# A change to a kernel

A Trainium2 kernel in raw Bass. Each change is traced through the code before it is run; then its result is given, and at the end why.

## The inputs

From the reference program:

~~~python
D_MODEL = 1024
BATCH = 1
SEQ = 256
DEPTH = 1
MEM_LEN = 256
NSA_HEAD_DIM = 64
NSA_WIDTH = D_MODEL // 2
NSA_HEADS = NSA_WIDTH // NSA_HEAD_DIM
NSA_KV_GROUPS = 2
NSA_Q_PER_KV = NSA_HEADS // NSA_KV_GROUPS
CMP_BLOCK = 32
CMP_STRIDE = 16
CMP_HIDDEN = 2 * NSA_HEAD_DIM
SLC_BLOCK = 64
SLC_TOPN = 16
SLC_QBLOCK = 64
WIN = 512
WIN_QBLOCK = 128
FORCE_SCORE = 1e4
HG_DK = 128
HG_DV = HG_DK
HG_HEADS = (D_MODEL - NSA_WIDTH) // HG_DK
HG_CHUNK = 64
XA_HEADS = 4
XA_HEAD_DIM = D_MODEL // XA_HEADS
PEER_HEADS = 8
PEER_NKEYS = 128
PEER_N_EXPERTS = PEER_NKEYS * PEER_NKEYS
PEER_DKEY = 128
PEER_TOPK = 16
PEER_TOKEN_BLOCK = 128
IN_SPLITS = (NSA_WIDTH,) + (NSA_KV_GROUPS * NSA_HEAD_DIM,) * 6 + (NSA_HEADS * 3,) + (HG_HEADS * HG_DK, HG_HEADS * HG_DK, HG_HEADS * HG_DV, HG_HEADS * HG_DV)
IN_COLS = sum(IN_SPLITS)
LN_EPS = 1e-5
NEG_INF = -1e30
DEEPNORM_ALPHA = (2.0 * DEPTH) ** 0.25
DEEPNORM_BETA = (8.0 * DEPTH) ** -0.25
_drawn_inputs = setup_inputs
def setup_inputs(seed: int = 0) -> dict:
    key = jax.random.key(seed)
    ks = jax.random.split(key, 18)
    def nrm(k, shape, scale):
        return jax.random.normal(k, shape, jnp.float32) * scale
    D = D_MODEL
    return {
        'x': nrm(ks[0], (BATCH, SEQ, D), 1.0),
        'mem': nrm(ks[1], (BATCH, MEM_LEN, D), 1.0),
        'w_in': nrm(ks[2], (DEPTH, D, IN_COLS), D ** -0.5),
        'cmp_pos': nrm(ks[3], (DEPTH, 2, CMP_BLOCK, NSA_HEAD_DIM), 0.1),
        'cmp_w1': nrm(ks[4], (DEPTH, 2, CMP_BLOCK * NSA_HEAD_DIM, CMP_HIDDEN), (CMP_BLOCK * NSA_HEAD_DIM) ** -0.5),
        'cmp_w2': nrm(ks[5], (DEPTH, 2, CMP_HIDDEN, NSA_HEAD_DIM), CMP_HIDDEN ** -0.5),
        'hgrn_lb_logits': nrm(ks[6], (DEPTH + 1, HG_HEADS, HG_DK), 0.5),
        'hgrn_norm_w': 1.0 + nrm(ks[7], (DEPTH, HG_HEADS, HG_DV), 0.02),
        'w_out': nrm(ks[8], (DEPTH, D, D), D ** -0.5 * DEEPNORM_BETA),
        'xa_wq': nrm(ks[9], (DEPTH, D, D), D ** -0.5),
        'xa_wkv': nrm(ks[10], (DEPTH, D, 2 * D), D ** -0.5),
        'xa_wo': nrm(ks[11], (DEPTH, D, D), D ** -0.5 * DEEPNORM_BETA),
        'peer_wq': nrm(ks[12], (DEPTH, D, PEER_HEADS * PEER_DKEY), D ** -0.5),
        'peer_subkeys': nrm(ks[13], (DEPTH, PEER_HEADS, 2, PEER_NKEYS, PEER_DKEY // 2), (PEER_DKEY // 2) ** -0.5),
        'peer_down': nrm(ks[14], (DEPTH, PEER_N_EXPERTS, D), D ** -0.5),
        'peer_up': nrm(ks[15], (DEPTH, PEER_N_EXPERTS, D), DEEPNORM_BETA),
        'ln_g': 1.0 + nrm(ks[16], (DEPTH, 3, D), 0.02),
        'ln_b': nrm(ks[17], (DEPTH, 3, D), 0.02),
    }
def setup_inputs(seed=0):
    import zlib
    import numpy as np
    out = dict(_drawn_inputs(seed))
    spreads = {}
    factors = {'hgrn_norm_w': 3.239}
    for name, (base, spread) in spreads.items():
        noise = np.random.default_rng([zlib.crc32(name.encode()), seed]).standard_normal(out[name].shape)
        drawn = base * np.exp(spread * noise) if base else spread * noise
        out[name] = jnp.asarray(drawn.astype(out[name].dtype))
    for name, factor in factors.items():
        out[name] = (out[name] * factor).astype(out[name].dtype)
    return out
~~~

## The kernel

This version passes the check below. Parts that the changes do not touch are left out, as marked.

~~~python
import numpy as np
import concourse.bass as bass
import concourse.mybir as mybir
FP32 = mybir.dt.float32
F32R = mybir.dt.float32r
BF16 = mybir.dt.bfloat16
F16 = mybir.dt.float16
U32 = mybir.dt.uint32
U16 = mybir.dt.uint16
ACT = mybir.ActivationFunctionType
ALU = mybir.AluOpType
AX = mybir.AxisListType
P = 128
D = 1024
S = 256
NT = S // P
KD = D // P
HD = 64
NH = 8
G = 2
REP = NH // G
CB, CS = 32, 16
NC = (S - CB) // CS + 1
HH = 4
XH = 4
PH = 8
TOPK = 16
NK = 128
E_TILES = NK * NK // P
ALPHA = 2.0 ** 0.25
EPS = 1e-5
VG = 2 * P + 3 * NH
RUNS = [("kc", "T", 0, 1), ("vc", "T", 0, 1), ("ks", "T", 0, 1), ("kw", "T", 0, 1), ("q", "T", 0, 4),
        ("vg", "R", 0, 1), ("hq", "T", 0, HH), ("hf", "T", 0, HH), ("hv", "R", 0, 1), ("hg", "R", 0, 1),
        ("mk", "T", 0, KD), ("mv", "R", 0, 1), ("wo", "R", 0, 2), ("mv", "R", 1, 1), ("xq", "T", 0, KD),
        ("xo", "R", 0, 2), ("pq", "R", 0, 2)]
OUTPUT_TILES = {"wo": [(0, 0), (0, 2), (1, 0), (0, 4), (0, 6), (1, 2), (1, 4), (1, 6)],
                "xo": [(0, 0), (1, 0), (0, 2), (0, 4), (0, 6), (1, 2), (1, 4), (1, 6)]}
JOINT, CROSS_JOINT = 3, 6
def plan():
    tiles, at, use = [], {}, 0
    for name, kind, i0, count in RUNS:
        at.setdefault(name, len(tiles))
        for i in range(i0, i0 + count):
            if kind == "T":
                tiles.append((name, kind, i, 0, KD, P, True, True, use))
                use += 1
            elif name in OUTPUT_TILES:
                for half, k in OUTPUT_TILES[name] if i == 0 else ():
                    tiles.append((name, kind, half, k, 2, 512, k == 0, k + 2 == KD, use + half * NT))
                use += NT
            else:
                cols = VG if name == "vg" else 512
                per = D // cols
                k = 0
                while k < KD:
                    m = min(per, KD - k)
                    tiles.append((name, kind, i, k, m, cols, k == 0, k + m == KD, use))
                    k += m
                use += NT
    return tiles, at, use
TILES, AT, USES = plan()
N1 = len(TILES)
DEPTH = 4
EARLY = 8
FIRST, WARM = 2, 28
LAST = 8
RING = 6
GATE_SCALE = 2.0 ** 15
HALF = E_TILES // 2
TOK = 8
SPAN, SETS = P // PH, 2
APART = SPAN * SETS
SD = S - APART
GROUPS = SD // TOK
VECTOR_READS = ("wo", "xo")
def consumers():
    count, out = 0, []
    for name, kind, i, k0, m, cols, first, last, use in TILES:
        if first:
            if name in VECTOR_READS:
                for t in range(NT):
                    out.append((1, 2 * i + t + 1 if name == "wo" else 4 + i + 2 * t + 1))
                continue
            if name == "pq":
                for t in range(NT):
                    out.append((0, count + i + 2 * t + 1))
                continue
            for _ in range(1 if kind == "T" else NT):
                count += 1
                out.append((0, count))
    return out
TAKEN = consumers()
def banks():
    where = []
    for name, kind, i, k0, m, cols, first, last, use in TILES:
        if first:
            for t in range(1 if kind == "T" else NT):
                home = {("wo", 0): 2, ("wo", 1): 4, ("xo", 1): 4, ("pq", 1): 4}.get((name, i))
                where.append((use + t) % 2 if home is None else home + t)
    before = [max((v for v in range(u) if where[v] == where[u]), default=None) for u in range(len(where))]
    return where, before
BANK, BEFORE = banks()
FIRST_HALVES = [n for n, (name, *_, last, use) in enumerate(TILES) if name in VECTOR_READS and last]
HALF_TAKEN = [n for n, (name, kind, *_, last, use) in enumerate(TILES) if name in ("hg", "mv") and last]
UNITS = []
for pair in range(REP // 2):
    UNITS += [(b, pair, t) for b in range(2) for t in range(NT)] + [(2, pair, 0)]
XU = len(UNITS)
def order():
    out = []
    n = 0
    def gemm(k):
        nonlocal n
        for _ in range(k):
            out.append(("gemm", n))
            if AT["hf"] <= n < AT["hf"] + HH:
                out.append(("decay", n - AT["hf"]))
            n += 1
    def bare(k):
        nonlocal n
        for _ in range(k):
            out.append(("bare", n))
            if AT["hf"] <= n < AT["hf"] + HH:
                out.append(("decay", n - AT["hf"]))
            n += 1
    gemm(AT["vg"])
    out.append(("blocks", 0))
    gemm(AT["hq"] - n)
    out += [("hidden", 0), ("scores", 0)]
    gemm(1)
    out.append(("gelu", 0))
    gemm(1)
    last = XU - 1
    for u in range(last + 1):
        out.append(("weigh", u))
        if u < 2:
            gemm(1)
        else:
            out.append(("feed_lo", n - 1))
        bare(1)
        if u >= 2:
            out.append(("level", (u - 2, 0)))
        out.append(("turn_probs", u))
        if u < last:
            out.append(("scores", u + 1))
        if u == 0:
            out.append(("compressed", 0))
        out.append(("feed_lo", n - 1))
        if u in (6, 7):
            out.append(("silu", u - 6))
        bare(1)
        assert u != 1 or n == AT["hv"]
        if u == 0:
            out.append(("feed_lo", n - 1))
        if u >= 2:
            out.append(("level", (u - 2, 1)))
        out.append(("values", u))
        if UNITS[u][0] == 2:
            out.append(("gather", UNITS[u][1]))
    out.append(("feed_lo", n - 1))
    gemm(1)
    out += [("level", (8, 0)), ("read_out", 0)]
    gemm(1)
    out += [("read_out", 1), ("rms", 0), ("rms", 1)]
    gemm(AT["wo"] + 2 - n)
    out += [("turn", 0), ("turn", 1), ("turn_lo", 0), ("turn_lo", 1)]
    gemm(KD - JOINT - 2)
    joint = range(n, n + JOINT)
    n += JOINT
    out += [("joint", joint[0]), ("norm", (0, 0))] + [("feed", m) for m in joint] + [("feed_lo", m) for m in joint[:2]]
    late = range(n, n + 4)
    n += 4
    out += [("bare", late[0]), ("turn", 2), ("norm", (0, 1)), ("bare", late[1]), ("feed_lo", joint[2]), ("bare", late[2]),
            ("turn", 3), ("turn_lo", 2), ("feed_lo", late[0]), ("turn_lo", 3), ("bare", late[3])]
    out += [("feed_lo", m) for m in late[1:]]
    assert n == AT["xq"]
    gemm(AT["xq"] - n)
    for stage in range(XH + 2):
        first = n
        bare(1)
        if 0 <= stage - 1 < XH:
            out.append(("cross_weigh", stage - 1))
        bare(1 if stage < XH else 0)
        out += [("feed_lo", m) for m in range(first, n)]
        out += [(what, stage - lag) for lag, what in ((2, "cross_values"), (1, "cross_probs"), (0, "cross_scores"))
                if 0 <= stage - lag < XH]
    assert n == AT["pq"] - CROSS_JOINT
    joint = range(n, n + CROSS_JOINT)
    n += CROSS_JOINT
    out += [("part", (m, 0)) for m in joint]
    out += [("feed", m) for m in joint[:4]] + [("feed_lo", m) for m in joint[:4]] + [("norm", (1, 0))]
    out += [("part", (m, 1)) for m in joint[:4]]
    out += [("turn", 4), ("half", 1), ("turn_lo", 4)] + [("part", (m, 1)) for m in joint[4:]]
    out += [("feed", m) for m in joint[4:]] + [("feed_lo", m) for m in joint[4:]]
    query = range(n, n + KD)
    n += KD
    assert n == N1
    out += [("feed", query[0]), ("moments", (1, 1)), ("feed", query[1]), ("feed_lo", query[0]), ("scale", (1, 1, 0)),
            ("feed_lo", query[1]), ("scale", (1, 1, 1))]
    out += [("feed", m) for m in query[2:4]] + [("feed_lo", m) for m in query[2:4]]
    out += [("part", (m, 0)) for m in query[:6]] + [("query", (0, 0)), ("turn", 5), ("turn_lo", 5)]
    out += [("part", (m, 0)) for m in query[6:]] + [("query", (1, 0))]
    out += [("part", (m, 1)) for m in query[:4]] + [("query", (0, 1)), ("turn_query", (0, 0)), ("part", (query[4], 1)),
            ("turn_query", (0, 1)), ("feed", query[4]), ("part", (query[5], 1)), ("route", 0), ("feed", query[5]),
            ("part", (query[6], 1)), ("route", 1), ("part", (query[7], 1)), ("query", (1, 1)), ("turn_query", (1, 0)),
            ("feed", query[6]), ("feed", query[7]), ("route", 2)]
    return out
ORDER = order()
DOWN, UP = N1, N1 + E_TILES
ALL = N1 + 2 * E_TILES
POOL_FROM, POOL_TO = N1, N1 + 34
DECODE = 8
WIDE = list(range(36, E_TILES))
DOT_AT = ([44 + 2 * q for q in range(11)] + [67 + 4 * q for q in range(13)]
          + [E_TILES + 61 + 2 * q for q in range(8)])
RAISE_AT = [E_TILES + 5 + 7 * q // 2 for q in range(SPAN)] + [E_TILES + 80 + 2 * q for q in range(SPAN)]
COEF_AT = [DOT_AT[SPAN * i + SPAN - 1] + 3 for i in range(SETS)]
SPLIT_AT = [E_TILES + 82, E_TILES + 114]
X_USE = [0] * SPAN + [1] * 8 + [2] * 8
X_AT, WEIGHTS_AT = E_TILES + 57, 50
USE = sorted([(at, "product", q) for q, at in enumerate(DOT_AT)] + [(at, "raise", q) for q, at in enumerate(RAISE_AT)])
TURN = {(what, q): r for r, (at, what, q) in enumerate(USE)}
GATHER_AHEAD = 5
ROWS = 3
WIDE_CHUNKS, SWITCH = 6, 60
FOLDED = E_TILES - LAST
FOLD_ORDER = (2, 3, 4, 5, 0, 1, 6, 7)
ROTATE = 32
GELU_LAG, SUM_LAG = 3, 2
def down_bank(j):
    return j % 2 if j < ROTATE else (j - ROTATE) % 6
def gelu_order():
    out = []
    for j in range(E_TILES + GELU_LAG):
        if j - GELU_LAG in WIDE:
            out.append(j - GELU_LAG)
        if j < E_TILES and j not in WIDE:
            out.append(j)
    assert sorted(out) == list(range(E_TILES))
    return out
GELUS = gelu_order()
H_COUNT = [max(GELUS.index(i) for i in range(j + 1)) + 1 for j in range(E_TILES)]
DOWN_BEFORE = [max((i for i in range(j) if down_bank(i) == down_bank(j)), default=None) for j in range(E_TILES)]
DOWN_LAST = [max(i for i in range(E_TILES) if down_bank(i) == b) for b in range(6)]
DECODE_AT = [22, 24] + [32 + 2 * k for k in range(DECODE - 2)]
DECODED = [(1, 0), (1, 1), (0, 0), (0, 1)]
def slot(n):
    if n < N1:
        return n % EARLY
    if UP + E_TILES - LAST <= n < UP + E_TILES - LAST + EARLY - RING:
        return RING + n - (UP + E_TILES - LAST)
    return (n - N1 + N1 % EARLY - (EARLY - RING if n >= UP + E_TILES - LAST else 0)) % RING
def act_slot(j):
    return j % 4 + (4 if j >= E_TILES - 4 else 0)
def slots():
    held, count, before, arrived = {}, [0] * EARLY, [], []
    for n in range(ALL):
        q = slot(n)
        before.append(held.get(q))
        held[q] = n
        count[q] += 16 if n >= FIRST else 0
        arrived.append(count[q])
    return before, arrived
SLOT_BEFORE, ARRIVED = slots()
def hi_slot(n):
    q = (n - AT["xo"]) % (2 * DEPTH)
    if AT["xo"] <= n < N1 and q >= DEPTH:
        return q
    if UP + E_TILES - LAST <= n < UP + E_TILES - 4:
        return 2 * DEPTH + n % DEPTH
    return n % DEPTH
def hi_slots():
    held, before = {q: AT["xo"] - 1 for q in range(DEPTH, 2 * DEPTH)}, []
    for n in range(ALL):
        before.append(held.get(hi_slot(n)))
        held[hi_slot(n)] = n
    return before
HI_BEFORE = hi_slots()
def apart_work(at):
    out = [("gather", r) for r, (when, what, q) in enumerate(USE) if when == at + GATHER_AHEAD]
    out += [(what, q) for when, what, q in USE if when == at]
    out += [("dot", q) for when, what, q in USE if what == "product" and when == at - 1]
    if at == X_AT:
        out.append(("copy_x", 2))
    if 0 <= at - WEIGHTS_AT < PH:
        out.append(("weights", at - WEIGHTS_AT))
    if at in SPLIT_AT:
        out.append(("split_raised", SPLIT_AT.index(at)))
    if at in COEF_AT:
        out.append(("coef", COEF_AT.index(at)))
    return out
def table_order():
    out = []
    g, turn = 0, None
    for j in range(E_TILES):
        out.append(("down", j))
        if j == 0:
            out += [("turn_query", (1, 1)), ("route", 3)]
        elif j < 3:
            out += [("route", 2 * j + 2), ("route", 2 * j + 3)]
        if j == 30:
            out.append(("softmax", 0))
        if j in DECODE_AT:
            out.append(("decode", DECODE_AT.index(j)))
        out += apart_work(j)
        if j == 44:
            out.append(("index", 0))
        if 0 < g <= GROUPS and turn == j - 1:
            out.append(("apply", g - 1))
        if g < GROUPS and j >= HALF + g * 17 // 8:
            out.append(("gates", g))
            g, turn = g + 1, j
        if j == E_TILES - 3:
            out += [("act", 0), ("act", 1)]
    out += [("act", 2), ("act", 3)]
    for j in range(E_TILES):
        if j == SWITCH - 1:
            out.append(("part", 0))
        out.append(("up", j) if j < E_TILES - LAST else ("last", j))
        while g < 2 * GROUPS and j >= (g - GROUPS) * 43 // 20:
            out.append(("gates", g))
            g += 1
        out += apart_work(E_TILES + j)
        if j + 4 < FOLDED + 2:
            out.append(("act", j + 4))
        if j in (FOLDED - DEPTH, FOLDED - DEPTH + 1):
            first = FOLDED + 2 * (j - FOLDED + DEPTH)
            out += [("late", first), ("late", first + 1)]
        if j == FOLDED - 1:
            out += [("fold", c) for c in FOLD_ORDER] + [("act", FOLDED + 2), ("act", FOLDED + 3)]
            for m in range(FOLDED + 4, E_TILES - 1):
                out += [("late", m), ("act", m)]
            out.append(("act", E_TILES - 1))
        if j == E_TILES - LAST:
            out.append(("late", E_TILES - 1))
    assert g == 2 * GROUPS
    return out
TABLE_ORDER = table_order()
class Steps:
    def __init__(self, engine, semaphore):
        self.engine, self.semaphore, self.count = engine, semaphore, 0
    def __call__(self, instruction):
        instruction.then_inc(self.semaphore, 1)
        self.count += 1
        return self.count
    def wait(self, count=None):
        self.engine.wait_ge(self.semaphore, self.count if count is None else count)
def build(nc, a):
    from contextlib import ExitStack
    ctx = ExitStack()
    with ctx:
        base = -(-nc.sbuf_base // 32) * 32
        place = {"at": base}
        def sb(name, shape, dt=FP32, at=None):
            size = int(np.prod(shape[1:])) * {FP32: 4, F32R: 4, BF16: 2, F16: 2, U32: 4}[dt]
            size = -(-size // 32) * 32
            where = place["at"] if at is None else at
            if at is None:
                place["at"] += size
            return nc.alloc_sbuf_tensor_at(name, shape, dt, offset=where)
        def ps(name, shape, dt=FP32):
            return ctx.enter_context(nc.psum_tensor(name, shape, dt))
        def sem(name):
            return ctx.enter_context(nc.semaphore(name))
        ident = sb("ident", [P, P])
        identb = sb("identb", [P, P], BF16)
        x2 = sb("x2", [P, NT, D])
        B_at = place["at"]
        b_two = sb("b_two", [P, 2, KD, S], F32R)
        b_hi, b_lo = b_two[:, 0], b_two[:, 1]
        hi = [sb(f"hi{i}", [P, D], F32R) for i in range(DEPTH)]
        raw, lo = [], []
        def raw_slot(i):
            at = place["at"]
            raw.append(sb(f"raw{i}", [P, D]))
            lo.append(sb(f"lo{i}", [P, D], F32R, at=at))
        for i in range(RING):
            raw_slot(i)
        R_at = place["at"]
        H = sb("H", [P, E_TILES, SD])
        rows_at = place["at"]
        rows = [sb(f"rows{i}", [P, D]) for i in range(ROWS)]
        late_at = place["at"]
        route_s = sb("route_s", [P, PH * NT, 2 * NK], at=R_at + 108 * 1024)
        place["at"] = R_at + 76 * 1024
        x_apart = [sb(f"x_apart{i}", [P, D], at=R_at + (152, 213, 80)[i] * 512) for i in range(3)]
        X_H = -(-46 * 1024 // (SD * 4))
        unit_w = sb("unit_w", [P, NT, 2, NK])
        unit_m = sb("unit_m", [P, NT, 2, TOPK])
        unit_c = sb("unit_c", [P, NT, TOPK, TOPK])
        unit_v = sb("unit_v", [P, NT, TOPK * TOPK])
        ranked_i = sb("ranked_i", [P, PH * NT, 2, TOPK], U32)
        ranked_f = sb("ranked_f", [P, PH * NT, 2, TOPK, 2], F16)
        picked_p = sb("picked_p", [P, PH * NT * TOPK], U32)
        picked_ab = sb("picked_ab", [P, 2, PH * NT * TOPK], U32)
        picked_f = sb("picked_f", [P, 2, PH * NT * TOPK], F16)
        picked_e = sb("picked_e", [P, 2, PH * NT, TOPK // 2, 2 * TOPK], F16)
        assert place["at"] <= R_at + 108 * 1024
        place["at"] = late_at
        chosen = sb("chosen", [P, 2, PH * NT, TOPK])
        chosen_s = sb("chosen_s", [P, PH * NT, TOPK])
        i1T = sb("i1T", [P, S], F16)
        i2T = sb("i2T", [P, S], F16)
        gT = sb("gT", [P, S])
        g_two = sb("g_two", [P, S // TOK, 2, TOK], F16)
        g_hi, g_lo = g_two[:, :, 0, :], g_two[:, :, 1, :]
        iota16 = sb("iota16", [P, TOPK, 2], F16)
        gate_z = sb("gate_z", [P, PH * NT])
        warm = sb("warm", [P, 8])
        route_at = place["at"]
        place["at"] += 288
        iota = sb("iota", [P, NK, 2], F16)
        one2 = [sb(f"one2_{i}", [P, TOK // 2, NK, 2], F16) for i in range(2)]
        same1 = sb("same1", [P, TOK // 2, HALF, 2], F16)
        one1 = [sb(f"one1_{i}", [P, 2, TOK // 2, HALF, 2], F16) for i in range(2)]
        one1_hi, one1_lo = ([one1[i][:, c] for i in range(2)] for c in range(2))
        act_at = place["at"]
        place["at"] += 2 * SD * 4
        expert = sb("expert", [P, SETS, TOPK], U32)
        dots = sb("dots", [P, SETS, TOPK])
        coefs = sb("coefs", [P, SETS, TOPK])
        expert_tok = sb("expert_tok", [P, PH, TOPK], U32)
        apart_w = sb("apart_w", [P, SETS, TOPK])
        raised_x = [sb(f"raised_x{i}", [P, D], at=at) for i, at in enumerate((B_at + 8192 + 4 * SD * 4, R_at + 36 * 1024))]
        turned_x = sb("turned_x", [P, KD, SD], at=R_at + 48 * 1024)
        part_x = sb("part_x", [P, KD - WIDE_CHUNKS, SD], at=R_at + 44 * 1024)
        raised_hi = [sb(f"raised_hi{i}", [P, D], F32R, at=R_at + (56 + 4 * i) * 1024) for i in range(SETS)]
        raised_lo = [sb(f"raised_lo{i}", [P, D], F32R, at=at)
                     for i, at in enumerate((B_at + 8192 + 4 * SD * 4, R_at + 36 * 1024))]
        of_token = sb("of_token", [P, P + SPAN], at=R_at + 64 * 1024)
        of_token_r = sb("of_token_r", [P, P + SPAN], F32R, at=R_at + 65 * 1024)
        RAISED_H = -(-66 * 1024 // (SD * 4))
        TURNED_H = -(-(48 * 1024 + KD * SD * 4) // (SD * 4))
        assert place["at"] <= nc.sbuf_usable_end, place["at"] - nc.sbuf_usable_end
        ln_last = sb("ln_last", [P, 2, D], at=B_at)
        act_two = [sb(f"act_two{i}", [P, 2, SD], F32R, at=at)
                   for i, at in enumerate((late_at, act_at, B_at + 8192, B_at + 8192 + 2 * SD * 4))]
        place["at"] = R_at + (EARLY - RING) * 4096
        hi_last = [sb(f"hi_last{i}", [P, D], F32R) for i in range(DEPTH)]
        for i in range(4, 8):
            act_two.append(sb(f"act_two{i}", [P, 2, SD], F32R))
        H_REUSED = -(-(place["at"] - R_at) // (SD * 4))
        RAW_REUSED = -(-(EARLY - RING) * 4096 // (SD * 4))
        assert place["at"] <= R_at + 36 * 1024
        place["at"] = R_at
        for i in range(RING, EARLY):
            raw_slot(i)
        o_at = place["at"]
        o_hi = sb("o_hi", [P, KD, S], F32R)
        o_lo = sb("o_lo", [P, KD, S], F32R)
        hi += [sb(f"hi{DEPTH + i}", [P, D], F32R, at=o_at + i * D * 4) for i in range(DEPTH)] + hi_last
        ln_gb = sb("ln_gb", [P, 2, D])
        xk_at = place["at"]
        xk = sb("xk", [P, KD, S])
        xT = sb("xT", [P, KD, S], at=xk_at)
        xq_at = place["at"]
        xq = sb("xq", [P, KD, S])
        memT = sb("memT", [P, KD, S], at=xq_at)
        xv_at = place["at"]
        xv = sb("xv", [P, NT, D])
        hg_t = sb("hg_t", [P, NT, 512], at=xv_at)
        qT = sb("qT", [P, REP, S])
        kT = [sb(f"kT{i}", [P, S]) for i in range(2)]
        vg = sb("vg", [P, NT, VG])
        gate = sb("gate", [P, NT, 3 * NH])
        kv_at = place["at"]
        kvc = sb("kvc", [P, 2, S])
        kcp = sb("kcp", [P, 2, G, S])
        blk = sb("blk", [P, 2, CB // 2, 32])
        pick = sb("pick", [P, 2 * G * NC])
        parts = sb("parts", [P, P])
        place["at"] = max(place["at"], kv_at + 8192)
        x_tok = sb("x_tok", [P, NT, D], at=kv_at)
        w1_at = place["at"]
        w1 = sb("w1", [P, 2, CB // 2, P])
        x1 = sb("x1", [P, NT, D], at=w1_at)
        w2 = sb("w2", [P, 2, HD])
        pos = sb("pos", [P, 2, CB // 2])
        hx = sb("hx", [P, 2 * G * NC])
        hy = sb("hy", [P, 2 * G * NC])
# ... lines 482 to 501 left out
        QF = sb("QF", [P, HH, S])
        KB = sb("KB", [P, HH, S])
# ... lines 504 to 515 left out
        rstd = sb("rstd", [P, NT, HH])
        assert place["at"] <= nc.sbuf_usable_end, place["at"] - nc.sbuf_usable_end
        qryT = sb("qryT", [P, PH, S], at=xk_at)
        subk = sb("subk", [P, PH, 2 * NK], at=kv_at)
        stats2 = sb("stats2", [P, NT, 2, 6], at=route_at)
        mv2 = sb("mv2", [P, NT, 2], at=route_at + 128)
# ... lines 522 to 565 left out
        shifted, gate_exp, gate_ready, index_done, index_out = (
            sem("shifted"), sem("gate_exp"), sem("gate_ready"), sem("index_done"), sem("index_out"))
# ... lines 568 to 578 left out
        one2_back = [sem(f"one2_back{i}") for i in range(2)]
        rows_in = [sem(f"rows_in{i}") for i in range(ROWS)]
        dve_step, silu_ready = sem("dve_step"), sem("silu_ready")
        first_half, third_quarter, half_filled = sem("first_half"), sem("third_quarter"), sem("half_filled")
        block = ctx.enter_context(nc.Block())
        def chunk_bank(c):
            return (psG[0][:], psG[1][:], psS[:, 0:512], psS[:, 512:1024], psT[:, 0:512], psT[:, 512:1024],
                    psO[:, 0:512], psO[:, 512:1024])[c]
        def unit(u):
            b, pair, t = UNITS[u]
            return b, pair, t, REP if b < 2 else G * NT * 2, P * (t + 1) if b < 2 else NC
        TURNED = (1, 2, 4, 6, 8, 10)
        def turned_out(i, b):
            return psG[i][:] if i < 2 else turned_bank(i)[:, b * 512:(b + 1) * 512]
        def turned_bank(i):
            return psT if i in (2, 5) else psO
        def pair_of(p):
            return (p_hi[:], p_lo[:]) if p == 0 else (o_hi[:, 2:4, :], o_lo[:, 2:4, :])
        def later_half(columns, L):
            return columns.rearrange("p (n b l) -> p n b l", b=2, l=L)[:, :, 1, :]
        def cross_half(h):
            return slice(h % 2 * 512, h % 2 * 512 + 512)
# ... lines 601 to 628 left out
        def _(pool):
# ... lines 630 to 658 left out
            def copy_x(i):
                first = P - APART + min(i, SETS - 1) * SPAN
                own = slice(first, first + SPAN)
                for h in range(PH):
                    pool.dma_start(x_apart[i][h * SPAN:(h + 1) * SPAN, :], x2[own, NT - 1, :]).then_inc(apart_x_in[i], 16)
            def save_one2(g):
                s = g % 2
                pool.wait_ge(one_ready, g + 1)
                pool.dma_start(a["one2"][g], one2[s][:].rearrange("p k n b -> p (k n b)")).then_inc(one2_out[s], 16)
            def load_one2(g):
                s = g % 2
                if g == GROUPS:
                    for i in range(2):
                        pool.wait_ge(one2_out[i], 16 * (GROUPS // 2))
                pool.wait_ge(gates_done, g - 1)
                pool.dma_start(one2[s][:].rearrange("p k n b -> p (k n b)"), a["one2"][g - GROUPS]).then_inc(one2_back[s], 16)
# ... lines 675 to 683 left out
            for what, j in TABLE_ORDER:
                if what == "gather":
                    at, use, q = USE[j]
                    pool.wait_ge(tile_used, DOWN + at - GATHER_AHEAD)
                    if j >= ROWS:
                        _, before, p = USE[j - ROWS]
                        pool.wait_ge(dots_done if before == "product" else raised, p + 1)
                    pool.indirect_dma_start(rows[j % ROWS][:], None, a["down_rows" if use == "product" else "up"],
                                            bass.IndirectOffsetOnAxis(expert[:, q // SPAN, q % SPAN:q % SPAN + 1], 0))\
                        .then_inc(rows_in[j % ROWS], 16)
                elif what == "copy_x":
                    pool.wait_ge(act_lo, X_H)
# ... lines 696 to 712 left out
        def _(act):
            def split(n):
                act.wait_ge(raw_in[slot(n)], ARRIVED[n])
                if n == UP + E_TILES - LAST:
                    act.wait_ge(act_lo, H_REUSED)
                if HI_BEFORE[n] is not None:
                    act.wait_ge(tile_used, HI_BEFORE[n] + 1)
                act.activation(hi[hi_slot(n)][:], raw[slot(n)][:], ACT.Copy).then_inc(hi_done, 1)
# ... lines 721 to 768 left out
            def take_probsT(u):
                b, g, t, heads, keys = unit(u)
                act.wait_ge(turned, u + 1)
                if u:
                    act.wait_ge(pv_done, u)
                if b == 2:
                    act.activation(probsT[0:NC, 0:heads * P], psT[0:NC, 0:heads * P], ACT.Copy).then_inc(probsT_ready, 1)
                else:
                    w = heads * P * (keys // P)
                    act.activation(probsT[:, 0:w], psT[:, 0:w], ACT.Copy).then_inc(probsT_ready, 1)
            def take_query(i):
                half, t = i
                act.wait_ge(query_turned, half * NT + t + 1)
                act.activation(qryT[:, 4 * half:4 * half + 4, t * P:(t + 1) * P],
                               (psT, psS)[half][:, t * 512:(t + 1) * 512].rearrange("p (k c) -> p k c", c=P), ACT.Copy)\
                    .then_inc(query_ready, 1)
            def take_scores(h):
                for u in range(h * NT, (h + 1) * NT):
                    act.wait_ge(score_done, u + 1)
                    act.activation(route_s[:, u % NT * PH + h, :],
                                   (psO, psT)[u % 4 // 2][:, u % 2 * 512:u % 2 * 512 + S], ACT.Copy).then_inc(score_out, 1)
            def cross_exps(h):
                act.wait_ge(cross_max, h + 1)
                if h >= 2:
                    act.wait_ge(cross_turned, h - 1)
                else:
                    act.wait_ge(turned, XU)
                for t in range(NT):
                    at = h % 2 * 512 + t * S
                    last = act.activation(probs[:, at:at + S], psS[:, at:at + S], ACT.Exp,
                                          bias=neg_max[:, h % 2, t:t + 1], scale=(D // XH) ** -0.5,
                                          accum_out=row_sum[:, h % 2, t:t + 1])
                last.then_inc(cross_exp, 1)
            def cross_take(h):
                act.wait_ge(cross_turned, h + 1)
                if h >= 2:
                    act.wait_ge(cross_valued, h - 1)
                else:
                    act.wait_ge(pv_done, XU)
                act.activation(probsT[:, cross_half(h)], psT[:, 0:512], ACT.Copy).then_inc(cross_probsT, 1)
# ... lines 809 to 897 left out
            def gelu_sum(j):
                if j in WIDE:
                    act.wait_ge(h_sum, WIDE.index(j) + 1)
                    act.activation(H[:, j, :], H[:, j, :], ACT.Gelu).then_inc(h_out, 1)
            act.wait_ge(const_in, 16 * 5)
            act.activation(warm[:], ident[:, 0:8], ACT.Gelu)
            for what, j in TABLE_ORDER:
# ... lines 905 to 913 left out
                elif what == "dot":
                    act.wait_ge(products, j + 1)
                    r = TURN["product", j] % ROWS
                    act.activation(rows[r][:], rows[r][:], ACT.Copy,
                                   accum_out=dots[:, j // SPAN, j % SPAN:j % SPAN + 1]).then_inc(dots_done, 1)
# ... lines 919 to 974 left out
        def _(dve):
            step = Steps(dve, dve_step)
            def rest(n):
                if POOL_FROM <= n < POOL_TO or n >= ALL:
                    return
                dve.wait_ge(hi_done, n + 1)
                dve.tensor_tensor(lo[slot(n)][:], raw[slot(n)][:], hi[hi_slot(n)][:].bitcast(FP32), ALU.subtract)\
                    .then_inc(lo_done, 1)
# ... lines 983 to 1000 left out
            def variance(t, st, m, eps=EPS):
                dve.bn_aggr(m[:, t, :], st[:, t, :, :].rearrange("p c s -> p (c s)")).then_inc(dve_step, 1)
                step.count += 1
                step.wait()
                dve.tensor_scalar(m[:, t, 1:2], m[:, t, 1:2], eps, None, ALU.add).then_inc(var_ready, 1)
            def normalize(w, t, z, m, sd, rs, gb, halves=range(2)):
                dve.wait_ge(ln_in, 32 * (w + 1))
                for h in halves:
                    half, ready = ((slice(0, D // 2), half_ready), (slice(D // 2, D), norm_ready))[h]
                    step(dve.scalar_tensor_tensor(out=z[:, half], in0=z[:, half], scalar=m[:, t, 0:1], in1=gb[:, 0, half],
                                                  op0=ALU.subtract, op1=ALU.mult))
                    if ready is half_ready:
                        dve.wait_ge(std_ready, 3 + w * NT + t)
                        step(dve.reciprocal(rs[:, t, 0:1], sd[:, t, 0:1]))
                    step.wait()
                    dve.scalar_tensor_tensor(out=z[:, half], in0=z[:, half], scalar=rs[:, t, 0:1], in1=gb[:, 1, half],
                                             op0=ALU.mult, op1=ALU.add).then_inc(ready, 1)
# ... lines 1018 to 1038 left out
            def cross_maxima(h):
                dve.wait_ge(cross_scored, h + 1)
                step(dve.tensor_reduce(row_max[:, 0:NT], psS[:, cross_half(h)].rearrange("p (t n) -> p t n", n=S),
                                       AX.X, ALU.max))
                step.wait()
                dve.tensor_scalar(neg_max[:, h % 2, 0:NT], row_max[:, 0:NT], -(D // XH) ** -0.5, None, ALU.mult)\
                    .then_inc(cross_max, 1)
            def cross_weigh(h):
                dve.wait_ge(cross_exp, h + 1)
                step(dve.reciprocal(coef[:, 0:NT], row_sum[:, h % 2, 0:NT]))
                step.wait()
                both = probs[:, cross_half(h)].rearrange("p (t n) -> p t n", n=S)
                dve.tensor_tensor(both, both, coef[:, 0:NT].unsqueeze(2).broadcast_to([P, NT, S]), ALU.mult)\
                    .then_inc(cross_weighed, 1)
# ... lines 1053 to 1077 left out
            def gather(p):
                dve.wait_ge(pair_hi, p + 1)
                high, low = pair_of(p)
                dve.tensor_tensor(low, psO[:, 0:512].rearrange("p (j n) -> p j n", n=S), high.bitcast(FP32), ALU.subtract)\
                    .then_inc(pair_lo, 1)
# ... lines 1083 to 1117 left out
            LOWEST = -3.0e38
            def route(h):
                lists = [(t, c) for t in range(NT) for c in range(2)]
                score = {(t, c): route_s[:, t * PH + h, c * NK:(c + 1) * NK] for t, c in lists}
                found, taken = {}, {}
                dve.wait_ge(score_out, NT * (h + 1))
# ... lines 1124 to 1156 left out
            for what, i in ORDER:
# ... lines 1158 to 1234 left out
                elif what == "level" and i[0] < 8:
# ... lines 1236 to 1249 left out
                    else:
                        L = 1 << (j - 1)
# ... lines 1252 to 1257 left out
                    if t == 1 and j >= 1:
                        L = 1 << (j - 1)
# ... lines 1260 to 1347 left out
            def gate_weights():
                dve.wait_ge(gate_exp, 1)
                step(dve.tensor_reduce(gate_z[:], chosen_s[:], AX.X, ALU.add))
                step.wait()
                step(dve.reciprocal(gate_z[:], gate_z[:]))
                step.wait()
                dve.tensor_tensor(chosen_s[:], chosen_s[:], gate_z[:].unsqueeze(2).broadcast_to([P, PH * NT, TOPK]),
                                  ALU.mult).then_inc(gate_ready, 1)
            def one_hot(g):
# ... lines 1357 to 1361 left out
                def pairs(x, n):
                    return x[:, t0:t0 + TOK].rearrange("p (k b) -> p k b", b=2).unsqueeze(2)\
                        .broadcast_to([P, TOK // 2, n, 2])
                def columns(c0, n):
                    return iota[:, c0:c0 + n, :].unsqueeze(1).broadcast_to([P, TOK // 2, n, 2])
                if half == 0:
                    if g >= 2:
                        dve.wait_ge(one2_out[s], 16 * (g // 2))
                    dve.tensor_tensor(one2[s][:], columns(0, NK), pairs(i2T, NK), ALU.is_equal)
                step(dve.tensor_tensor(same1[:], columns(half * HALF, HALF), pairs(i1T, HALF), ALU.is_equal))
                step.wait()
# ... lines 1373 to 1375 left out
            def apply_gates(g):
                half, t0, s = g // GROUPS, g % GROUPS * TOK, g % 2 if g < GROUPS else 1
                if g % GROUPS == 0:
                    dve.wait_ge(h_out, H_COUNT[(half + 1) * HALF - 1])
                dve.wait_ge(gates_done, g + 1)
                h = H[:, half * HALF:(half + 1) * HALF, t0:t0 + TOK]
                dve.tensor_tensor(h, psO[:, s * 512:(s + 1) * 512].rearrange("p (k j) -> p j k", k=TOK), h, ALU.mult)\
                    .then_inc(gated, 1)
            def add_low(j):
                dve.wait_ge(h_low, WIDE.index(j) + 1)
                dve.tensor_tensor(H[:, j, :], chunk_bank(down_bank(j))[:, 0:SD], H[:, j, :], ALU.add).then_inc(h_sum, 1)
            def product(k):
                r = TURN["product", k]
                dve.wait_ge(rows_in[r % ROWS], 16 * (r // ROWS + 1))
                if k == X_USE.index(X_USE[k]):
                    dve.wait_ge(apart_x_in[X_USE[k]], 16 * PH)
                dve.tensor_tensor(rows[r % ROWS][:], rows[r % ROWS][:], x_apart[X_USE[k]][:], ALU.mult)\
                    .then_inc(products, 1)
            def coefficients(i):
                if i == 0:
                    dve.wait_ge(apart_w_in, 16 * PH * SETS)
                dve.wait_ge(apart_gelu, i + 1)
                step(dve.scalar_tensor_tensor(out=coefs[:, i, :], in0=dots[:, i, :], scalar=GATE_SCALE,
                                              in1=apart_w[:, i, :], op0=ALU.mult, op1=ALU.mult))
            def raise_rows(q):
                i, k = q // SPAN, q % SPAN
                r = TURN["raise", q]
                dve.wait_ge(rows_in[r % ROWS], 16 * (r // ROWS + 1))
                if k == 0:
                    step.wait()
                else:
                    dve.wait_ge(raised, q)
                if k == 0:
                    dve.tensor_scalar(raised_x[i][:], rows[r % ROWS][:], coefs[:, i, 0:1], None, ALU.mult)\
                        .then_inc(raised, 1)
                else:
                    dve.scalar_tensor_tensor(out=raised_x[i][:], in0=rows[r % ROWS][:],
                                             scalar=coefs[:, i, k:k + 1], in1=raised_x[i][:],
                                             op0=ALU.mult, op1=ALU.add).then_inc(raised, 1)
            def split_raised(i):
                if i == 0:
                    dve.wait_ge(act_hi, RAISED_H)
                    step(dve.memset(of_token[:], 0.0))
                    step.wait()
                    dve.tensor_reduce(of_token[:, P - SPAN:P], ident[:].rearrange("p (h t) -> p t h", t=SPAN),
                                      AX.X, ALU.add).then_inc(of_token_ready, 1)
                dve.wait_ge(raised_high, i + 1)
                dve.tensor_tensor(raised_lo[i][:], raised_x[i][:], raised_hi[i][:].bitcast(FP32), ALU.subtract)\
                    .then_inc(raised_low, 1)
            def fold(c):
                dve.wait_ge(fold_low, FOLD_ORDER.index(c) + 1)
                total = turned_x[:, c, :]
                if c >= WIDE_CHUNKS:
                    dve.wait_ge(part_out, 1)
                    step(dve.tensor_tensor(total, part_x[:, c - WIDE_CHUNKS, :], total, ALU.add))
                    step.wait()
                dve.tensor_tensor(total, chunk_bank(c)[:, 0:SD], total, ALU.add).then_inc(folded, 1)
            for what, j in TABLE_ORDER:
# ... lines 1434 to 1455 left out
                elif what == "decode":
                    decode(j)
                    if j == 3:
                        step.wait()
                        dve.scalar_tensor_tensor(out=expert_tok[:], in0=chosen[:, 0, PH:2 * PH, :], scalar=float(NK),
                                                 in1=chosen[:, 1, PH:2 * PH, :], op0=ALU.mult, op1=ALU.add)\
                            .then_inc(expert_ready, 1)
# ... lines 1463 to 1496 left out
        def _(pe):
            def three(out, hi_l, lo_l, hi_r, lo_r, start, stop):
                pe.matmul(out, hi_l, hi_r, start=start, stop=False)
                pe.matmul(out, hi_l, lo_r, start=False, stop=False)
                return pe.matmul(out, lo_l, hi_r, start=False, stop=stop)
            def lo_wait(n):
                if POOL_FROM <= n < POOL_TO:
                    pe.wait_ge(lo_pool, n - POOL_FROM + 1)
                else:
                    pe.wait_ge(lo_done, n + 1 if n < POOL_FROM else n + 1 - (POOL_TO - POOL_FROM))
# ... lines 1507 to 1583 left out
            def turn_query(i):
                half, t = i
                pe.wait_ge(act_took, TAKEN[TILES[AT["pq"] + 4 * half][8] + t][1])
                pe.wait_ge(turn_lo, TURNED[5])
                for h in range(4):
                    mm = pe.transpose((psT, psS)[half][:, t * 512 + h * P:t * 512 + (h + 1) * P],
                                      q_tok[:, half * NT + t, h * P:(h + 1) * P], ident[:])
                mm.then_inc(query_turned, 1)
            def route(h):
                if h == 0:
                    pe.wait_ge(subk_in, 48)
                pe.wait_ge(query_ready, NT if h < 4 else 2 * NT)
                for u in range(h * NT, (h + 1) * NT):
                    if u >= 4:
                        pe.wait_ge(score_out, u - 3)
                    t = u % NT
                    pe.matmul((psO, psT)[u % 4 // 2][:, u % 2 * 512:u % 2 * 512 + S],
                              qryT[:, h, t * P:(t + 1) * P], subk[:, h, :], start=True, stop=True).then_inc(score_done, 1)
# ... lines 1602 to 1665 left out
            def cross_scores(h):
                pe.wait_ge(act_took, TAKEN[TILES[AT["xq"] + 2 * h + 1][8]][1])
                if h >= 2:
                    pe.wait_ge(cross_exp, h - 1)
                else:
                    pe.wait_ge(turn_lo, TURNED[3])
                for t in range(NT):
                    at = h % 2 * 512 + t * S
                    for kk in range(2):
                        mm = pe.matmul(psS[:, at:at + S], xq[:, 2 * h + kk, t * P:(t + 1) * P],
                                       xk[:, 2 * h + kk, :], start=kk == 0, stop=kk == 1)
                mm.then_inc(cross_scored, 1)
            def cross_probs(h):
                pe.wait_ge(cross_weighed, h + 1)
                if h:
                    pe.wait_ge(cross_probsT, h)
                for t in range(NT):
                    for kb in range(2):
                        mm = pe.transpose(psT[:, (t * 2 + kb) * P:(t * 2 + kb + 1) * P],
                                          probs[:, h % 2 * 512 + t * S + kb * P:h % 2 * 512 + t * S + (kb + 1) * P],
                                          ident[:])
                mm.then_inc(cross_turned, 1)
            def cross_values(h):
                pe.wait_ge(cross_probsT, h + 1)
                if h >= 2:
                    pe.wait_ge(cross_lo, h - 1)
                turned_probs = probsT[:, cross_half(h)].rearrange("p (t k n) -> p t k n", t=NT, k=2)
                for d in range(2):
                    at = h % 2 * 512 + d * S
                    for kb in range(2):
                        mm = pe.matmul(psO[:, at:at + S].rearrange("p (t n) -> p t n", t=NT),
                                       xv[:, kb, (2 * h + d) * P:(2 * h + d + 1) * P], turned_probs[:, :, kb, :],
                                       start=kb == 0, stop=kb == 1)
                mm.then_inc(cross_valued, 1)
# ... lines 1700 to 1702 left out
            for what, i in ORDER:
# ... lines 1704 to 1747 left out
                elif what == "level":
# ... lines 1749 to 1756 left out
                    for h in range(HH):
# ... lines 1758 to 1766 left out
                        else:
                            L = 1 << (j - 1)
# ... lines 1769 to 1809 left out
            def bank_free(j):
                if j is None:
                    return
                if j in WIDE:
                    pe.wait_ge(h_sum, WIDE.index(j) + 1)
                else:
                    pe.wait_ge(h_out, GELUS.index(j) + 1)
# ... lines 1817 to 1895 left out
            def up(tiles):
                for j in tiles:
                    lo_wait(UP + j)
                    pe.wait_ge(act_lo, j + 1)
                for c in range(KD) if len(tiles) == 1 else FOLD_ORDER:
                    if tiles[0] == 0 and c < WIDE_CHUNKS:
                        bank_free(DOWN_LAST[c])
                    if tiles[0] == SWITCH and c == WIDE_CHUNKS:
                        pe.wait_ge(part_out, 1)
                        pe.wait_ge(gated, 2 * GROUPS)
                    for j in tiles:
                        up_chunk(j, c)
# ... lines 1908 to 1931 left out
def tile_of(w):
    return w.reshape(KD, P, P).transpose(1, 0, 2).reshape(P, D)
# ... lines 1934 to 1949 left out
def constants():
# ... lines 1951 to 1959 left out
    return {"ident": np.eye(P, dtype=np.float32), "identb": np.eye(P).astype(bf),
            "iota": np.broadcast_to(i[None, :, None], (P, NK, 2)).astype(np.float16),
            "iota16": np.broadcast_to(np.arange(TOPK)[:, None], (P, TOPK, 2)).astype(np.float16),
            "causal": np.where(t > s, -1e30, 0.0).astype(bf),
# ... lines 1964 to 1966 left out
def kernel(x, mem, w_in, cmp_pos, cmp_w1, cmp_w2, hgrn_lb_logits, hgrn_norm_w, w_out,
# ... lines 1968 to 1972 left out
    sub = f(peer_subkeys)[0]
    subk = np.zeros((P, PH, 2 * NK), np.float32)
    for c in range(2):
        subk[c * 64:(c + 1) * 64, :, c * NK:(c + 1) * NK] = sub[:, c].transpose(2, 0, 1)
    arrays = {
        "xT": x.T.reshape(KD, P, S).transpose(1, 0, 2),
# ... lines 1979 to 1995 left out
    aps = {k: nc.dram_tensor(f"in_{k}", v.shape, mybir.dt.from_np(v.dtype), kind="ExternalInput").ap()
           for k, v in arrays.items()}
    aps["one2"] = nc.dram_tensor("one2_kept", (GROUPS, P, TOK * NK), F16, kind="Internal").ap()
    aps["out"] = nc.dram_tensor("out_x", (S, D), FP32, kind="ExternalOutput").ap()
# ... lines 2000 to 2003 left out
~~~

## The check

Each version is built for the chip and then run in the instruction-level simulator with its race detector on. The run must end, and the outputs must be finite and agree with the reference within bounds. A version can fail by a data race, a semaphore race, a deadlock, NaN or inf, wrong values, a read of memory that it has not written, or a refusal by the build. The simulator fills memory that was never written with NaN and refuses most reads of bytes that still belong to an earlier tile.

## Change 1, to the kernel above

~~~diff
--- before.py
+++ after.py
@@ -65,7 +65,7 @@
 EARLY = 8
 FIRST, WARM = 2, 28
 LAST = 8
-RING = 6
+RING = 7
 GATE_SCALE = 2.0 ** 15
 HALF = E_TILES // 2
 TOK = 8
@@ -212,7 +212,7 @@
 POOL_FROM, POOL_TO = N1, N1 + 34
 DECODE = 8
 WIDE = list(range(36, E_TILES))
-DOT_AT = ([44 + 2 * q for q in range(11)] + [67 + 4 * q for q in range(13)]
+DOT_AT = ([44 + 2 * q for q in range(11)] + [66, 70, 74, 77, 80] + [84 + 4 * q for q in range(8)]
           + [E_TILES + 61 + 2 * q for q in range(8)])
 RAISE_AT = [E_TILES + 5 + 7 * q // 2 for q in range(SPAN)] + [E_TILES + 80 + 2 * q for q in range(SPAN)]
 COEF_AT = [DOT_AT[SPAN * i + SPAN - 1] + 3 for i in range(SETS)]
@@ -222,7 +222,7 @@
 USE = sorted([(at, "product", q) for q, at in enumerate(DOT_AT)] + [(at, "raise", q) for q, at in enumerate(RAISE_AT)])
 TURN = {(what, q): r for r, (at, what, q) in enumerate(USE)}
 GATHER_AHEAD = 5
-ROWS = 3
+ROWS = 2
 WIDE_CHUNKS, SWITCH = 6, 60
 FOLDED = E_TILES - LAST
 FOLD_ORDER = (2, 3, 4, 5, 0, 1, 6, 7)
@@ -382,9 +382,9 @@
         rows_at = place["at"]
         rows = [sb(f"rows{i}", [P, D]) for i in range(ROWS)]
         late_at = place["at"]
-        route_s = sb("route_s", [P, PH * NT, 2 * NK], at=R_at + 108 * 1024)
-        place["at"] = R_at + 76 * 1024
-        x_apart = [sb(f"x_apart{i}", [P, D], at=R_at + (152, 213, 80)[i] * 512) for i in range(3)]
+        route_s = sb("route_s", [P, PH * NT, 2 * NK], at=R_at + 104 * 1024)
+        place["at"] = R_at + 72 * 1024
+        x_apart = [sb(f"x_apart{i}", [P, D], at=R_at + (144, 213, 80)[i] * 512) for i in range(3)]
         X_H = -(-46 * 1024 // (SD * 4))
         unit_w = sb("unit_w", [P, NT, 2, NK])
         unit_m = sb("unit_m", [P, NT, 2, TOPK])
@@ -396,7 +396,7 @@
         picked_ab = sb("picked_ab", [P, 2, PH * NT * TOPK], U32)
         picked_f = sb("picked_f", [P, 2, PH * NT * TOPK], F16)
         picked_e = sb("picked_e", [P, 2, PH * NT, TOPK // 2, 2 * TOPK], F16)
-        assert place["at"] <= R_at + 108 * 1024
+        assert place["at"] <= R_at + 104 * 1024
         place["at"] = late_at
         chosen = sb("chosen", [P, 2, PH * NT, TOPK])
         chosen_s = sb("chosen_s", [P, PH * NT, TOPK])
~~~

### Trace

1. Hunks.
 - `RING = 7`: slot(), SLOT_BEFORE, ARRIVED, the raw/lo buffers, R_at, hi_last, H_REUSED and RAW_REUSED.
 - DOT_AT: uses 11 to 23 of `product` and `dot`, and COEF_AT[0].
 - `ROWS = 2`: the rows buffers, rows_in semaphores, and the gather's reuse wait.
 - route_s, the unit_* base and x_apart[0] go down 4 KiB relative to R_at. x_apart[1] and [2] keep their offsets.
 - The assert bound becomes 104 KiB.

2. Tile slots. RUNS gives 8+3+4+4+4+4+8+4+8+4+8+8+8 = 75, so N1=75, DOWN=75, UP=203, ALL=331. Early tiles 67..74 sit in slots 3,4,5,6,7,0,1,2. New slot(75) = (0+3)%7 = 3, whose holder is 67; 76, 77, 78 take 4, 5, 6; 79 takes 0 (holder 72). A middle tile, 200: 128%7 = 2, holder 193. At the end, 322 is 250%7 = 5; 323 takes the special branch, 7+0 = 7 (holder 71); 324 is (252-1)%7 = 6; 325..330 take 0..5. The last eight tiles occupy 7,6,0,1,2,3,4,5, all distinct. Both tables come from slot(), so the printed `act.wait_ge(raw_in[slot(n)], ARRIVED[n])` follows. The stream code is left out.

3. Space. R_at rises by 4096. H is 128*896 = 114688 B = 112 KiB; rows is 8 KiB instead of 12. late_at is new R_at+120 KiB, which is old R_at+124 KiB: the same absolute address. The early region starts with one raw slot instead of two, so o_at is also unchanged, and so is everything after it. Both final asserts see unchanged totals.

4. Unit region sum: 2048+256+2048+2048+2048+2048+1024+2048+1024+16384 = 30976 B = 30.25 KiB. 72+30.25 = 102.25, within 104. route_s is 16 KiB: 104 to 120 = late_at exactly. Reused head of H: 4+16+4*1.75 = 27 KiB, below 36. H_REUSED = ceil(27648/896) = 31; RAW_REUSED = ceil(4096/896) = 5. Both constants are derived.

5. Does H now overwrite early buffers too soon? H[0] lies on raw7, which holds tile 71, and H[4] reaches o_at (byte 4096), where hi[4..7] hold tiles 71..74. PE reads those in the `part` entries, all before ("down", 0) on its in-order queue. H[0] comes from down's matmuls, so its write follows. qryT at relative 28 KiB begins at tile 32, while the last route is in iteration 2. ln_gb at 20 KiB is tile 22, after the norms. No early overlap remains.

6. x_apart[0] is relative 72..76 KiB: 73728/896 = 82.3, so H[82] is the first tile over it (formerly H[86]). Its last product is q=15. Old DOT_AT[15] = 83 would now be too late. The new list is 44..64, 66, 70, 74, 77, 80, so q=15 falls at 80. The ACT dot falls at 81 (`when == at - 1`) and executes `act.wait_ge(products, j + 1)` before ACT comes to ("down", 82). add_low reads H[82], so an earlier engine write makes it; the down body is left out, but a write in iteration 82 on ACT is behind that wait. DVE's own add_low waits for `h_low`, which ACT raises behind that wait. The margin is small but an ordering edge exists.

7. x_apart[1] is relative 106.5..110.5 KiB, H tiles from 109056/896 = 121.7. Its last product q=23 is at 84+28 = 112, clear. At the other end it covers route_s rows 2..6 where it formerly covered rows 0..2. Would copy_x(1) hit heads 3..6 still unread? Its call is left out. x_apart[0] covers unit_w, which is presumably scratch for every route, so a pool wait covering all routes would be needed for copy 0 already. If copy 1 shares it, route_s is free. x_apart[2], part_x, turned_x and raised_hi keep their offsets to H, so X_H = 53 still fits.

8. Counts. DOT_AT has 11+5+8+8 = 32 entries. COEF_AT[0] = 80+3 = 83, after dot 15 at 81. The weights items at 50..57 precede it. X_USE switches at q=16, at 84.

9. rows reuse. Gather r waits for USE[r-2]: `dots_done` or `raised` of p+1. DVE waits `16 * (r // ROWS + 1)`. r=0 and 1 wait 16, r=2 waits 32 in slot 0; r=2 is issued only after dot 0, hence after DVE passed its wait for 16. Neither a data race on rows nor a mixed semaphore count follows. rows[0] and rows[1] occupy old rows[1] and rows[2], inside dead route_s.

10. Can Pool block ahead of the others and close a cycle? Gather r stands in iteration at-5. With spacing 2 the needed dot stands at at-3. r=2 is in iteration 43 and needs dot 0 in 45; r=10 in 59 needs 61; r=11 in 61 needs dot 9 in 63. Pool's low splits end by tile 33, and the gates start at 64. Inside the gate phase: r=12 in 65 needs dot 10 in 65; r=13 in 69 needs 67; r=14 in 72 needs 71; r=15 in 75 needs 75; r=16 in 79 needs 78; r=17 in 83 needs 81. So no gather there waits past its own iteration, which is where one_hot(g) needs `one2_out`. With the old list, r=12 (67) in 62 would need dot 10 in 65, which the new spacing avoids.

11. Does Pool hold anything for ("index", 44) that ACT needs before dot 0 in 45? The index body on Pool is left out; nothing printed shows such an item. The cycle would require one.

12. Up phase. Raises are at E+5, 8, 12, ..., 57: the gather at at-5 needs the raise at at-7, already earlier. The product at E+61 (gather 56) needs raise 54; E+63 (58) needs 57. E+65 (60) needs the dot at 62, but the last gates are at E+58, `load_one2` no later, and copy_x(2) is at E+57, all before. The products to E+75 are alike. Raise E+80 (75) needs dot 74; E+84 (79) needs raise 80, whose operands were gathered in iteration 75. No printed Pool work lies between for others to need. No cycle.

13. Weighing. No printed line yields a fault. The change keeps absolute addresses where early buffers live, and retimes the dots as H[82] requires. The riskiest access is ACT's write of H[82] over x_apart[0], closed by `act.wait_ge(products, j + 1)` in iteration 81. What remains are the unseen Pool lines: copy_x(1) over route_s and the index item. The forecast is a pass.

Verdict before the run: it passes the check (chance of passing: 80 in 100).

### Result

The version passed the check. It also gave the right result on a Trainium2 chip.

## Why change 1 passed

A near version failed with a data race:

~~~text
RaceCondition: Single-core race (core 0)
WRITE(x_apart0_75) without proper synchronization with prior op READ(ranked_i_82) which is DVE instruction #564, but this WRITE is only synchronized with DVE instructions through #563. The current op is SDMA packets on SWDGE queue 0 (qPoolDynamic) engines 0,1,2,3,4,5,6,7,8,9,10,11,12,13,14,15 (#22 on engine 0).
Prior Instruction I-4633 : DVE TensorCopy out=[dt.float16@ranked_f_83_set:[[1024, 128], [1, 1024]]] in=[dt.uint32@ranked_i_82_set:[[512, 128], [1, 512], [0, 2]]]  update:S[dve_step]++1
[cut]
~~~

From that version to this one:

~~~diff
--- before.py
+++ after.py
@@ -213,5 +213,5 @@
 DECODE = 8
 WIDE = list(range(36, E_TILES))
-DOT_AT = ([44 + 2 * q for q in range(11)] + [67 + 4 * q for q in range(13)]
+DOT_AT = ([44 + 2 * q for q in range(11)] + [66, 70, 74, 77, 80] + [84 + 4 * q for q in range(8)]
           + [E_TILES + 61 + 2 * q for q in range(8)])
 RAISE_AT = [E_TILES + 5 + 7 * q // 2 for q in range(SPAN)] + [E_TILES + 80 + 2 * q for q in range(SPAN)]
@@ -385,5 +385,5 @@
         route_s = sb("route_s", [P, PH * NT, 2 * NK], at=R_at + 104 * 1024)
         place["at"] = R_at + 72 * 1024
-        x_apart = [sb(f"x_apart{i}", [P, D], at=R_at + (152, 213, 80)[i] * 512) for i in range(3)]
+        x_apart = [sb(f"x_apart{i}", [P, D], at=R_at + (144, 213, 80)[i] * 512) for i in range(3)]
         X_H = -(-46 * 1024 // (SD * 4))
         unit_w = sb("unit_w", [P, NT, 2, NK])
~~~

`x_apart[0]` is laid over routing scratch, and the vector engine may still have a part of that scratch to read when Pool copies x into the buffer. The change moves the scratch base to `R_at + 72 * 1024` and the buffer to `144 * 512`, also 72 KiB, so the overlap stays as in the passing kernel (76 and 76 KiB). Its 4096 bytes cover `unit_w` (0 to 2048), `unit_m` (to 2304) and 1792 bytes of `unit_c`. `ranked_i` begins at 6400.

The near version moved the scratch but kept `152 * 512`. Its buffer then covered scratch bytes 4096 to 8192: the last 256 bytes of `unit_c`, all of `unit_v` and the first 1792 bytes of `ranked_i`. The message names that pair: the DMA's write of `x_apart0`, ordered only through DVE #563, against the TensorCopy #564 that reads `ranked_i` for `ranked_f`. The copy's wait is left out, but the message shows it stops one instruction short of that read.

Lowering the buffer makes H reach it at tile 82 (73728/896 = 82.3) instead of 86. The old list put product 15 at 83 and its dot at 84. The new list puts them at 80 and 81, and ACT's `act.wait_ge(products, j + 1)` there precedes its work of iteration 82.

The deciding rule, from code and message, is that an overlay which Pool copies over the vector engine's scratch may cover only bytes whose last reader its wait includes.

The trace in hindsight. The forecast was right. Step 6 decided the late end of `x_apart[0]`: tile 82 against product 80. The early end was only guessed in step 7, "presumably scratch for every route"; it did not check that `ranked_i`, read later, lies outside. Step 10 is false in "With the old list, r=12 (67) in 62 would need dot 10 in 65": at 67 stands r=11, gathered in 62, needing dot 9 in 63; r=12 is at 71, gathered in 66. Step 11 writes ("index", 44), but the printed item is `("index", 0)`, placed in iteration 44. Steps 7 and 11 rest on left-out Pool lines. The pass shows no race of copy 1 with `route_s` and no cycle through the index item in the simulated run; the chip run gave the right result.

To carry over. When scratch is moved under a buffer laid over it, list which scratch arrays the buffer covers after the move and check that its wait includes the last reader of each. Then recompute which later tile overwrites the buffer, and check that its last use comes before that.
